# A change to a kernel

A Trainium2 kernel in raw Bass. Each change is traced through the code before it is run; then its result is given, and at the end why.

## The inputs

From the reference program:

~~~python
D_MODEL = 1024
BATCH = 1
SEQ = 256
DEPTH = 1
GRID_W = 64
CTX_LEN = 256
CHUNK = 128
RET_HEADS = 4
RET_DK = 128
RET_DV = 128
ML_HEADS = 4
ML_DH = 128
RET_W = RET_HEADS * RET_DK
RET_VW = RET_HEADS * RET_DV
ML_W = ML_HEADS * ML_DH
N_ML_GATES = 4 * ML_HEADS
FFN_HIDDEN = -((-8 * D_MODEL) // (3 * 256)) * 256
ROPE_BASE = 10000.0
EPS = 1e-6
IN_WIDTHS = (RET_W, RET_W, RET_VW, RET_VW, ML_W, ML_W, ML_W, ML_W, N_ML_GATES, D_MODEL, D_MODEL)
IN_COLS = sum(IN_WIDTHS)
DEPTH_2 = 2
NORM_EPS = 1e-6
NEG_INF = -1e30
A_HEADS = 8
A_KV_HEADS = 2
A_HEAD_DIM = 64
WINDOW = 128
A_BLOCK = 128
B_WIDTH = 512
B_GROUPS = 4
B_CHUNK = 128
C_HEADS = 8
C_Q_LORA = 384
C_KV_LORA = 256
C_NOPE = 64
C_ROPE = 32
C_V = 64
C_BLOCK = 128
D_WIDTH = 512
D_CONV = 3
N_EXPERTS = 16
EXPERT_FF = 1024
EC_FACTOR = 2
A_Q_W = A_HEADS * A_HEAD_DIM
A_KV_W = A_KV_HEADS * A_HEAD_DIM
EVEN_CTX_COLS = 2 * A_KV_W
EVEN_IN = EVEN_CTX_COLS + A_Q_W + 2 * B_WIDTH
EVEN_OUT = A_Q_W + B_WIDTH
def setup_inputs(seed=0):
    out = dict(first_inputs(seed))
    for name, value in second_inputs(seed + 1).items():
        if name != "x":
            out[name + "_2"] = value
    return out
def setup_inputs(seed=0):
    import zlib
    import numpy as np
    out = dict(_drawn_inputs(seed))
    spreads = {}
    factors = {'norm1_gain': 4.389,
     'norm2_gain': 7.098,
     'mod_b_2': 3.621,
     'norm2_g_2': 3.657,
     'ev_sink_2': 8.0,
     'ev_sgu_norm_g_2': 5.561,
     'ev_sgu_b_2': 2.891,
     'od_q_norm_g_2': 8.0,
     'od_w_uq_2': 2.916,
     'od_kv_norm_g_2': 8.0}
    for name, (base, spread) in spreads.items():
        noise = np.random.default_rng([zlib.crc32(name.encode()), seed]).standard_normal(out[name].shape)
        drawn = base * np.exp(spread * noise) if base else spread * noise
        out[name] = jnp.asarray(drawn.astype(out[name].dtype))
    for name, factor in factors.items():
        out[name] = (out[name] * factor).astype(out[name].dtype)
    return out
~~~

## The kernel

This version passes the check below. Parts that the changes do not touch are left out, as marked.

~~~python
from contextlib import ExitStack
import concourse.bass as bass
import numpy as np
from concourse import mybir
F32 = mybir.dt.float32
ACT = mybir.ActivationFunctionType
ALU = mybir.AluOpType
AX = mybir.AxisListType.X
P = 128
D = 1024
KD = D // P
N = 256
TC = N // P
HEADS = 4
FFN = 2816
KF = FFN // P
EPS = 1e-6
SLOTS = 6
E = 16
CAP = 32
FF = 1024
AH = 8
BIG = -1e30
DEPTH2 = 2
HD_SCALE = float(P) ** -0.5
C_ID, C_LE, C_GE, C_ONE, C_SWAP, C_SEL, C_IOTA, C_END = 0, 128, 256, 384, 512, 640, 644, 676
R_TS, R_ST, R_T1, R_TR, R_COS, R_SIN, R_SF, R_SB, R_END = 0, 256, 512, 768, 1024, 1280, 1536, 1538, 1540
M_COS, M_SIN, M_SWAP, M_HI, M_LO, M_END = 0, 256, 512, 640, 768, 896
V_BADA, V_BM = 0, 48
V_N1, V_N2, V_FG, V_C, V_CC = 144, 152, 160, 168, 176
V_M1, V_M2, V_FG2, V_C2, V_CC2 = 184, 200, 216, 224, 232
V_EVB, V_KV, V_QN, V_CONV, V_END = 240, 244, 246, 249, 261
V_TILES = -(-V_END // P)
def rope_table(per_head, heads):
    half = per_head // 2
    nf = per_head // 4
    inv = (10000.0 ** (-np.arange(nf, dtype=np.float32) / np.float32(nf))).astype(np.float32)
    rows = (np.arange(N) // 64).astype(np.float32)
    cols = (np.arange(N) % 64).astype(np.float32)
    ang = np.concatenate([rows[:, None] * inv, cols[:, None] * inv], axis=1).astype(np.float32)
    cos, sin = np.cos(ang).T.astype(np.float32), np.sin(ang).T.astype(np.float32)
    assert cos.shape[0] == half
    return (np.tile(np.concatenate([cos, cos]), (heads, 1)),
            np.tile(np.concatenate([-sin, sin]), (heads, 1)))
def swap_matrix(size, per_head, start=0):
    m = np.zeros((P, P), np.float32)
    half = per_head // 2
    for i in range(start, size):
        o = (i - start) % per_head
        m[i + half if o < half else i - half, i] = 1.0
    return m
# ... lines 52 to 84 left out
    def __init__(self, banks, filled, drained):
        self.banks, self.filled, self.drained = banks, filled, drained
        self.number = {}
    def new(self, job):
        assert job not in self.number, job
        self.number[job] = len(self.number)
        return self.at(job)[1]
    def at(self, job):
        n = self.number[job]
        return n % 8, n // 8 + 1
    def bank(self, job):
        return self.banks[:, self.at(job)[0], :]
    def is_free(self, job):
        b, turn = self.at(job)
        return self.drained[b], turn - 1
    def fills(self, job):
        return self.filled[self.at(job)[0]], 1
    def is_filled(self, job):
        b, turn = self.at(job)
        return self.filled[b], turn
    def is_drained(self, job):
        b, turn = self.at(job)
        return self.drained[b], turn
class Lane:
    def __init__(self, jobs, own, flag):
        self.jobs, self.own, self.flag = jobs, own, flag
        self.n, self.raised, self.last = 0, {}, None
    def steps(self):
        self.n += 1
        self.last = (self.own, self.n)
        return self.own, 1
    def raises(self, name):
        self.raised[name] = self.raised.get(name, 0) + 1
        self.last = (self.flag(name), self.raised[name])
        return self.flag(name), 1
    def frees(self, job):
        self.last = self.jobs.is_drained(job)
        return self.last[0], 1
def two_blocks(nc, t, out):
    with ExitStack() as ctx:
        def sb(name, cols):
            return ctx.enter_context(nc.sbuf_tensor(name, [P, cols], F32))
        semaphores = {}
        def flag(name):
            if name not in semaphores:
                semaphores[name] = ctx.enter_context(nc.semaphore(name))
            return semaphores[name]
        ring = ctx.enter_context(nc.sbuf_tensor("ring", [P, SLOTS, 4096], F32))
        arena = sb("arena", 16384)
        xT = ctx.enter_context(nc.sbuf_tensor("xT", [P, KD, N], F32))
        cT = ctx.enter_context(nc.sbuf_tensor("cT", [P, KD, N], F32))
        hT = ctx.enter_context(nc.sbuf_tensor("hT", [P, 2, KD, N], F32))
        const = sb("const", C_END)
        phase = sb("phase", R_END)
        vec = sb("vec", V_END)
        mod = ctx.enter_context(nc.sbuf_tensor("mod", [P, 3, 48, 2], F32))
        sil_c = ctx.enter_context(nc.sbuf_tensor("sil_c", [P, KD, 32], F32))
        modrow = sb("modrow", 512)
        small = sb("small", 232)
        banks = ctx.enter_context(nc.psum_tensor("banks", [P, 8, 512], F32))
        def carve(at, *shape):
            n = int(np.prod(shape))
            assert at + n <= 16384, (at, shape)
            v = arena[:, at:at + n]
            if len(shape) == 1:
                return v
            names = "abcd"[:len(shape)]
            return v.rearrange(f"p ({' '.join(names)}) -> p {' '.join(names)}",
                               **dict(zip(names[1:], shape[1:])))
        ident = const[:, C_ID:C_ID + P]
# ... lines 155 to 191 left out
        gcols = ctx.enter_context(nc.sbuf_tensor("gcols", [P, 4, 32 + HEADS], F32))
        wcols = ctx.enter_context(nc.sbuf_tensor("wcols", [P, TC, 32 + HEADS], F32))
# ... lines 194 to 208 left out
        e_o = carve(7168, 4, 512)
# ... lines 210 to 219 left out
        o_o = carve(8192, TC, 512)
        o_p, o_pT = carve(9216, 2, 512), carve(10240, 2, 4, P)
        o_cat = hctx
        tokens_of = carve(8192, 4, D)
        y_of = [carve(8192, 4, D), hT[:].rearrange("p a b c -> p (a b c)").rearrange("p (g n) -> p g n", g=4)]
        GT = [carve(12288, 4, N), carve(13312, 4, N)]
# ... lines 226 to 240 left out
        def rows_of(w, c0, width):
            return w.rearrange("(k p) n -> p k n", p=P)[:, :, c0:c0 + width]
        def block_of(name, *parts):
            blocks.append((name, parts))
        def w8(name, w, c0, width):
            block_of(name, (0, (KD, width), rows_of(w, c0, width)))
# ... lines 247 to 298 left out
        jobs = Jobs(banks, filled, drained)
        arrived = [flag(f"weights_in_slot_{s}") for s in range(SLOTS)]
        XJ = 7
# ... lines 302 to 317 left out
        A_TILES = [(0, c, h) for c in range(TC) for h in range(AH)]
        C_TILES = [(1, c, h) for c in range(TC) for h in range(AH)]
        EVEN_TILES, ODD_TILES = A_TILES + C_TILES, A_TILES
        MODS = ([("a", b) for b in range(12)] + [("b", b) for b in range(12)] + [("c", b) for b in range(12)])
        MODL = {"a": 0, "b": 1, "c": 2}
        @block.tensor
        def _(eng):
            mm = nc.tensor.matmul
            def arrives(name):
                return arrived[index[name] % SLOTS], landed[name]
            def slot(name, width):
                return ring[:, index[name] % SLOTS, 0:4096 // width * width].rearrange("p (k n) -> p k n", n=width)
            def used(name, job):
                last_job[name] = job
            def turn(job, pieces):
                o = jobs.bank(job)
                for at, src in pieces:
                    k = src.shape[0]
                    m = src.shape[1]
                    ins = nc.tensor.transpose(o[0:m, at:at + k], src, ident[0:k, 0:k])
                return ins
# ... lines 339 to 352 left out
            def mod_cols(l, b):
                eng.wait_ge(*jobs.is_drained(f"mod_{l}{b}"))
                job = f"modT_{l}{b}"
                if jobs.new(job) > 1:
                    eng.wait_ge(*jobs.is_free(job))
                o = jobs.bank(job)
                c0 = C_SEL + (0 if l == "a" else 2)
                for c in range(4):
                    ins = mm(o[:, 2 * c:2 * c + 2], modrow[:, P * c:P * c + P], const[:, c0:c0 + 2],
                             start=True, stop=True)
                ins.then_inc(*jobs.fills(job))
            pending = []
            def mods(l, b):
                if pending:
                    mod_cols(*pending.pop())
                mod_rows(l, b)
                pending.append((l, b))
            def mods_end():
                while pending:
                    mod_cols(*pending.pop())
            def sum_squares(tag, s):
                if jobs.new(f"{tag}_ss{s}") > 1:
                    eng.wait_ge(*jobs.is_free(f"{tag}_ss{s}"))
                o = jobs.bank(f"{tag}_ss{s}")
                for k in range(KD):
                    if k % 2 == 0:
                        sum_squares.n += 1
                        eng.wait_ge(flag("squares"), sum_squares.n)
                    ins = mm(o[:, 0:N], ones, hT[:, s, k, :], start=(k == 0), stop=(k == KD - 1))
                ins.then_inc(*jobs.fills(f"{tag}_ss{s}"))
            sum_squares.n = 0
            def project(pieces):
                for dst, terms in pieces:
                    for i, (a, b) in enumerate(terms):
                        ins = mm(dst, a, b, start=(i == 0), stop=(i == len(terms) - 1))
                return ins
            def token_major(o, s, c, w):
                return [(o[:, :], [(hT[:, s, k, P * c:P * c + P], w[:, k, :]) for k in range(KD)])]
# ... lines 391 to 501 left out
            def ret_scores(h):
                job = f"rs{h}"
                if jobs.new(job) > 1:
                    eng.wait_ge(*jobs.is_free(job))
                o = jobs.bank(job)
                project([(o[:, N * s:N * s + N], [(rkT[:, h, P * s:P * s + P], rqT[:, h, :])])
                                 for s in range(TC)]).then_inc(*jobs.fills(job))
# ... lines 509 to 645 left out
            def attention(tag, tiles, scores, values):
                T = len(tiles)
                for i in range(T + 3):
                    if i < T:
                        s, c, h = tiles[i]
                        job = f"{tag}_s{i}"
                        if jobs.new(job) > 1:
                            eng.wait_ge(*jobs.is_free(job))
                        o = jobs.bank(job)
                        a, b = scores(s, c, h)
                        masked = tag == "ea" and s == 0
                        ins = mm(o[:, 0:b.shape[-1]], a, b, start=True, stop=not masked, skip_group_check=True)
                        if masked:
                            at, m = ((P, M_HI), (0, M_LO))[c]
                            ins = mm(o[:, at:at + P], ident, phase[:, m:m + P], start=False, stop=True,
                                     skip_group_check=True)
                        ins.then_inc(*jobs.fills(job))
                    if 2 <= i < T + 2:
                        j = i - 2
                        kc = 4 if tiles[j][0] == 0 else 2
                        eng.wait_ge(*jobs.is_drained(f"{tag}_s{j}"))
                        if jobs.new(f"{tag}_t{j}") > 1:
                            eng.wait_ge(*jobs.is_free(f"{tag}_t{j}"))
                        turn(f"{tag}_t{j}", [(P * q, att_p[:, j % 2, P * q:P * q + P]) for q in range(kc)]).then_inc(*jobs.fills(f"{tag}_t{j}"))
                    if i >= 3:
                        j = i - 3
                        s, c, h = tiles[j]
                        eng.wait_ge(*jobs.is_drained(f"{tag}_t{j}"))
                        job = f"{tag}_o{j}"
                        if jobs.new(job) > 1:
                            eng.wait_ge(*jobs.is_free(job))
                        o = jobs.bank(job)
                        kc = range(4) if s == 0 else range(2)
                        project([(o[:, 0:64], [(att_pT[:, j % 2, q, :], values(s, q, h)) for q in kc])]).then_inc(*jobs.fills(job))
                    if tag == "ea" and i % 3 == 1:
                        mods("c", i // 3)
                mods_end()
# ... lines 683 to 743 left out
            def e_scores(s, c, h):
                r = 64 * (h // 4)
                return (e_q[r:r + 64, h % 4, N * s + P * c:N * s + P * c + P],
                        e_k[r:r + 64, N * s:512])
# ... lines 748 to 780 left out
            def routed(l, streams, hname):
# ... lines 782 to 791 left out
                project([(o[:, E * (2 * s + c):E * (2 * s + c) + E],
                                  [(hT[:, s, k, P * c:P * c + P], rws[l][:, k, :]) for k in range(KD)])
                                 for s in streams for c in range(TC)]).then_inc(*jobs.fills(job))
                for s in streams:
                    for c in range(TC):
                        for a in range(2):
                            if jobs.new(f"th{l}{s}{c}{a}") > 1:
                                eng.wait_ge(*jobs.is_free(f"th{l}{s}{c}{a}"))
                            turn(f"th{l}{s}{c}{a}", [(P * j, hT[:, s, 4 * a + j, P * c:P * c + P]) for j in range(4)]).then_inc(*jobs.fills(f"th{l}{s}{c}{a}"))
                eng.wait_ge(flag("affinities"), l + 1)
                if jobs.new(f"at{l}") > 1:
                    eng.wait_ge(*jobs.is_free(f"at{l}"))
                turn(f"at{l}", [(P * c, affp[:, c, :]) for c in range(TC)]).then_inc(*jobs.fills(f"at{l}"))
                eng.wait_ge(flag("chosen"), l + 1)
                if jobs.new(f"mk{l}") > 1:
# ... lines 807 to 811 left out
                    eng.wait_ge(*jobs.is_free(job))
                o = jobs.bank(job)
                project([(o[:, 0:48], [(tri_le, mt[:, 0, :])]),
                                 (o[:, 48:96], [(ones, mt[:, 0, :]), (tri_le, mt[:, 1, :])])]).then_inc(*jobs.fills(job))
                for s in streams:
                    eng.wait_ge(flag("selection"), sum(len(q) for q in ([0, 1], [0])[:l]) + s + 1)
                    for k in range(KD):
                        job = f"ga{l}{s}{k}"
                        if jobs.new(job) > 1:
                            eng.wait_ge(*jobs.is_free(job))
                        o = jobs.bank(job)
                        project([(o[:, :], [(tokens_of[:, 2 * s + c, P * k:P * k + P], sel_of[2 * s][:, c, :])
                                                    for c in range(TC)])]).then_inc(*jobs.fills(job))
                for s in streams:
                    eng.wait_ge(flag("weighted"), sum(len(q) for q in ([0, 1], [0])[:l]) + s + 1)
                    for g in range(0, 4, 2):
                        if jobs.new(f"GT{l}{s}{g}") > 1:
# ... lines 829 to 831 left out
            def experts(l, G):
                M = P // G
                W = FF // G
# ... lines 835 to 837 left out
                with eng.Fori(0, 4) as g4:
                    for i in range(4):
                        e = g4 * 4 + i
                        def stage_in(which):
                            for half in range(2):
                                j = 2 * which + half
                                eng.wait_ge(arrived[at[j]], g4 * 64 + (16 * i + base[j]))
                                yield half, ring[:, at[j], :].rearrange("p (k n) -> p k n", n=FF)
                        eng.wait_ge(flag("expert_tokens"), g4 * 4 + (E * l + i + 1))
# ... lines 847 to 869 left out
            def combine(l, streams):
                eng.wait_ge(flag("y_by_act"), E * (l + 1))
                eng.wait_ge(flag("y_by_dve"), E * (l + 1))
                for s in streams:
                    for n in range(4):
                        job = f"cb{l}{s}{n}"
                        if jobs.new(job) > 1:
                            eng.wait_ge(*jobs.is_free(job))
                        o = jobs.bank(job)
                        project([(o[:, N * j:N * j + N],
                                          [(y_of[s][:, g, P * (2 * n + j):P * (2 * n + j) + P], GT[s][:, g, :])
                                           for g in range(4)]) for j in range(2)]).then_inc(*jobs.fills(job))
# ... lines 882 to 1025 left out
        def _(eng):
            def load(i):
                name, parts = blocks[i]
                for off, (a, w), src in parts:
                    dst = ring[:, i % SLOTS, 0:a * w].rearrange("p (a w) -> p a w", w=w)
                    eng.dma_start(dst[:, :, off:off + src.shape[2]], src).then_inc(arrived[i % SLOTS], 16)
            def release(i):
                if i >= SLOTS:
                    eng.wait_ge(*jobs.is_filled(last_job[blocks[i - SLOTS][0]]))
# ... lines 1035 to 1068 left out
                def part(e, j):
                    w, half = parts[j]
                    src = t[w][l][bass.ds(e, 1)] if not isinstance(e, int) else t[w][l][e:e + 1]
                    src = src.rearrange("a (k p) n -> p (a k) n", p=P)[:, 4 * half:4 * half + 4, :]
                    s = (first + j) % SLOTS
                    eng.dma_start(ring[:, s, :].rearrange("p (k n) -> p k n", n=FF), src).then_inc(arrived[s], 16)
# ... lines 1075 to 1083 left out
            def after_experts(l, lo, hi, done):
                for i in range(lo, hi):
                    j = i - first_experts[l] - 6 * E
                    if j < SLOTS:
                        eng.wait_ge(flag("experts_pe"), XJ * E * (l + 1) - XJ + done[j])
                    else:
                        release(i)
                    load(i)
            done = experts(0)
            eng.wait_ge(flag("att_out_even"), 1)
            eng.dma_start(phase[:, 0:M_END], t["const_odd"]).then_inc(flag("odd_consts_in"), 16)
            after_experts(0, index["ock"], first_experts[1], done)
            experts(1)
# ... lines 1097 to 1101 left out
        def flat(a):
            names = "abcd"[:len(a.shape) - 1]
            return a.rearrange(f"p {' '.join(names)} -> p ({' '.join(names)})") if len(names) > 1 else a
        def columns(a, n):
            return a.unsqueeze(2).broadcast_to((a.shape[0], a.shape[1], n))
        def over(a, n):
            return a.unsqueeze(1).broadcast_to((a.shape[0], n, a.shape[1]))
        def shift_of(L, which, c, k):
            return mod[:, L, KD * which + k, c:c + 1]
        x_junk = carve(15648, P)
        def x_slots(l):
            return carve(0, E, KD, CAP * (2 - l))
        @block.scalar
        def _(eng):
            act = Lane(jobs, flag("act_done"), flag)
            A = nc.scalar.activation
            def mod_copy(l, b):
                eng.wait_ge(*jobs.is_filled(f"mod_{l}{b}"))
                o = jobs.bank(f"mod_{l}{b}")
                A(modrow[:], o[:, :], ACT.Copy).then_inc(*act.frees(f"mod_{l}{b}"))
            def squares(s, src, residuals=None):
                eng.wait_ge(*act.last)
                for a in range(4):
                    for job in (residuals[a] if residuals else ()):
                        eng.wait_ge(*jobs.is_drained(job))
                    A(hT[:, s, 2 * a:2 * a + 2], src[:, 2 * a:2 * a + 2], ACT.Square).then_inc(*act.raises("squares"))
            def stds(tag, s, width=N, n=D):
                eng.wait_ge(*jobs.is_filled(f"{tag}_ss{s}"))
                o = jobs.bank(f"{tag}_ss{s}")
                eng.wait_ge(*act.last)
                A(o[:, 0:width], o[:, 0:width], ACT.Sqrt, scale=1.0 / n, bias=eps).then_inc(*act.raises("std"))
            def affine(tag, s, L, c, which, hname):
                eng.wait_ge(*jobs.is_drained(f"{tag}_ss{s}"))
                for k in range(KD // 2):
                    ins = A(hT[:, s, k, :], hT[:, s, k, :], ACT.Identity, scale=gainA[:, s, k:k + 1],
                            bias=shift_of(L, which, c, k))
                ins.then_inc(*act.raises(hname))
            eng.wait_ge(flag("small_set"), 1)
            eng.wait_ge(*jobs.is_drained(f"vec{V_TILES - 1}"))
# ... lines 1141 to 1143 left out
            for a in range(4):
                eng.wait_ge(*jobs.is_filled(f"xt0{a}"))
                o = jobs.bank(f"xt0{a}")
                A(xT[:, 2 * a:2 * a + 2, :], o[:, :].rearrange("p (b n) -> p b n", b=2), ACT.Copy).then_inc(*act.frees(f"xt0{a}"))
            for a in range(4):
                eng.wait_ge(*jobs.is_drained(f"xt1{a}"))
# ... lines 1150 to 1156 left out
            affine("n1", 0, 0, 0, 0, "h1_0")
            def log_sigmoid_part(dst, x, flagged):
                eng.wait_ge(*act.last)
                A(dst, x, ACT.Abs).then_inc(*act.steps())
                eng.wait_ge(*act.last)
                A(dst, dst, ACT.Exp, scale=-1.0).then_inc(*act.steps())
                eng.wait_ge(*act.last)
                A(dst, dst, ACT.Ln, bias=ones[0:dst.shape[0], 0:1]).then_inc(*act.raises(flagged))
            eng.wait_ge(flag("decay_in"), 16)
            log_sigmoid_part(segs[:, 0:8], lg, "log1p")
# ... lines 1167 to 1169 left out
            for i, s in enumerate((1, 0)):
# ... lines 1171 to 1176 left out
                else:
                    A(rG[0:64, :], rG[0:64, :], ACT.Exp, scale=-1.0).then_inc(*act.raises("row_exp"))
            for n, dst in (("rk", rkT), ("rv", rv), ("mk", mkT), ("mv", mv)):
                for c in range(TC):
# ... lines 1181 to 1230 left out
            def ml_exps(h):
                if h >= 2:
                    eng.wait_ge(*jobs.is_filled(f"mo{h - 2}1"))
                for d in range(2):
                    job = f"cr{h}{d}"
                    eng.wait_ge(*jobs.is_filled(job))
                    o = jobs.bank(job)
                    eng.wait_ge(flag("ml_w"), 2 * h + d + 1)
                    A(q_ml[:, h % 2, d, :], o[:, 0:N], ACT.Exp, scale=-1.0,
                                bias=mc_rep[:, 32 * d + h:32 * d + h + 1]).then_inc(*act.frees(job))
                    A(p_ml[:, h % 2, d, :], p_ml[:, h % 2, d, :], ACT.Exp, scale=-1.0).then_inc(*act.raises("ml_weighted"))
            def ml_abs(h):
                for c in range(TC):
                    eng.wait_ge(*jobs.is_filled(f"mo{h}{c}"))
                    o = jobs.bank(f"mo{h}{c}")
                    eng.wait_ge(*act.last)
                    A(dn[:, (2 * h + c) % 4, :], o[:, 0:258].rearrange("p (d n) -> p d n", d=2)[:, :, P],
                               ACT.Abs).then_inc(*act.raises("abs_den"))
# ... lines 1249 to 1303 left out
            def attention(tag, tiles, p, pT, scale, with_sink):
                T = len(tiles)
                for i in range(T + 3):
                    if 2 <= i < T + 2:
                        j = i - 2
                        eng.wait_ge(*jobs.is_filled(f"{tag}_t{j}"))
                        o = jobs.bank(f"{tag}_t{j}")
                        kc = 4 if tiles[j][0] == 0 else 2
                        if j >= 2:
                            eng.wait_ge(*jobs.is_filled(f"{tag}_o{j - 2}"))
                        A(pT[:, j % 2, 0:kc, :], o[:, 0:P * kc].rearrange("p (k n) -> p k n", n=P), ACT.Copy).then_inc(*act.frees(f"{tag}_t{j}"))
                    if i < T:
                        s, c, h = tiles[i]
                        w = 512 if s == 0 else N
                        eng.wait_ge(*jobs.is_filled(f"{tag}_s{i}"))
                        o = jobs.bank(f"{tag}_s{i}")
                        if i >= 2:
                            eng.wait_ge(*jobs.is_filled(f"{tag}_t{i - 2}"))
                        eng.wait_ge(flag(f"neg_max_{tag}"), i + 1)
                        if with_sink:
                            A(att[:, i % 8, 3:4], sink[:, h:h + 1], ACT.Exp, bias=att[:, i % 8, 1:2]).then_inc(*act.steps())
                        A(p[:, i % 2, 0:w], o[:, 0:w], ACT.Exp, bias=att[:, i % 8, 1:2], scale=scale,
                                    accum_out=att[:, i % 8, 2:3]).then_inc(*act.frees(f"{tag}_s{i}"))
                    if tag == "ea" and i % 3 == 1:
                        mod_copy("c", i // 3)
# ... lines 1329 to 1332 left out
            o = jobs.bank("e_k")
            A(e_k, o[:, :], ACT.Copy).then_inc(*act.frees("e_k"))
            for j in range(4):
                eng.wait_ge(*jobs.is_filled(f"e_q{j}"))
                o = jobs.bank(f"e_q{j}")
                A(e_q[:, j, :], o[:, :], ACT.Copy).then_inc(*act.frees(f"e_q{j}"))
            for c in range(4):
                eng.wait_ge(*jobs.is_filled(f"eu{c}"))
# ... lines 1341 to 1347 left out
            eng.wait_ge(*act.last)
            A(lnst[:, :, 2], lnst[:, :, 2], ACT.Sqrt, scale=1.0 / 512, bias=eps).then_inc(*act.raises("sgu_std"))
            eng.wait_ge(flag("sink_in"), 16)
            attention("ea", EVEN_TILES, e_p, e_pT, 64.0 ** -0.5, True)
            for c in range(4):
                eng.wait_ge(*jobs.is_filled(f"ect{c}0"))
                o = jobs.bank(f"ect{c}0")
                A(e_cat[:, 0:4, P * c:P * c + P], o[:, :].rearrange("p (j n) -> p j n", n=P), ACT.Copy).then_inc(*act.frees(f"ect{c}0"))
            def routed(l, streams, tag, L, hname, residuals):
                for s in streams:
# ... lines 1358 to 1360 left out
                for s in streams:
                    affine(tag, s, L, s, 3, f"{hname}_{s}")
                eng.wait_ge(flag("logits"), l + 1)
                eng.wait_ge(*act.last)
                A(logit[:, 0:32 * len(streams)], logit[:, 0:32 * len(streams)], ACT.Exp).then_inc(*act.raises("router_exp"))
                for s in streams:
                    for c in range(TC):
                        eng.wait_ge(*jobs.is_filled(f"th{l}{s}{c}1"))
                        o = jobs.bank(f"th{l}{s}{c}1")
                        A(tokens_of[:, 2 * s + c, 512:1024], o[:, :], ACT.Copy).then_inc(*act.frees(f"th{l}{s}{c}1"))
                for s in streams:
                    for k in range(1, KD, 2):
                        eng.wait_ge(*jobs.is_filled(f"ga{l}{s}{k}"))
                        o = jobs.bank(f"ga{l}{s}{k}")
                        A(x_slots(l)[:, :, k, CAP * s:CAP * s + CAP], o[:, :].rearrange("p (e m) -> p e m", e=E), ACT.Copy).then_inc(*act.frees(f"ga{l}{s}{k}"))
            def experts(l, G):
                W = FF // G
                eng.wait_ge(flag("expert_tokens"), E * l + 1)
                with eng.Fori(0, 4) as g4:
                    for i in range(4):
# ... lines 1381 to 1383 left out
                        eng.wait_ge(flag("experts_pe"), n + 5)
                        A(x_gT[:, 0:W], banks[:, 2, 0:W], ACT.Copy).then_inc(flag("expert_gatedT"), 1)
                        eng.wait_ge(flag("experts_pe"), n + 7)
                        for q in range(G // 2):
# ... lines 1388 to 1405 left out
            for j in range(2):
                eng.wait_ge(*jobs.is_filled(f"ock{j}"))
                o = jobs.bank(f"ock{j}")
                A(o_ckv[:, j, :], o[:, :], ACT.Copy).then_inc(*act.frees(f"ock{j}"))
            eng.wait_ge(*jobs.is_filled("okr"))
            o = jobs.bank("okr")
            A(o_kr[64:96, :], o[64:96, :], ACT.Copy).then_inc(*act.frees("okr"))
            eng.wait_ge(*act.last)
            A(o_sq[:], o_ckv[:], ACT.Square).then_inc(*act.raises("sq_kv"))
            for j in range(3):
                eng.wait_ge(*jobs.is_filled(f"ocq{j}"))
                o = jobs.bank(f"ocq{j}")
                A(o_cq[:, j, :], o[:, 0:N], ACT.Copy).then_inc(*act.frees(f"ocq{j}"))
            for n, dst in (("ogb", o_gb), ("ogc", o_gc), ("ohh", o_hh)):
                for a in range(2):
# ... lines 1421 to 1441 left out
            for a in range(4):
                eng.wait_ge(*jobs.is_filled(f"oq{a}"))
                o = jobs.bank(f"oq{a}")
                A(flat(o_q[0:96, 2 * a:2 * a + 2, :]), o[0:96, :], ACT.Copy).then_inc(*act.frees(f"oq{a}"))
            eng.wait_ge(flag("q_normed"), 1)
            eng.wait_ge(*jobs.is_filled("oq3"))
            attention("oa", ODD_TILES, o_p, o_pT, 96.0 ** -0.5, False)
            for c in range(TC):
                eng.wait_ge(*jobs.is_filled(f"oct{c}"))
                o = jobs.bank(f"oct{c}")
                A(o_cat[:, 0:4, P * c:P * c + P], o[:, :].rearrange("p (j n) -> p j n", n=P), ACT.Copy).then_inc(*act.frees(f"oct{c}"))
            routed(1, (0,), "r1", 2, "h6", [[f"oo{a}"] for a in range(4)])
            experts(1, 4)
# ... lines 1455 to 1460 left out
            for c in range(TC):
                eng.wait_ge(*jobs.is_filled(f"out{c}0"))
                o = jobs.bank(f"out{c}0")
                A(stage[0][:, c, 0:512], o[:, :], ACT.Copy).then_inc(*act.frees(f"out{c}0"))
        @block.vector
        def _(eng):
            dve = Lane(jobs, flag("dve_done"), flag)
            V = nc.vector
            TT, TS, STT = V.tensor_tensor, V.tensor_scalar, V.scalar_tensor_tensor
            stds_seen = [0]
            def mod_evac(l, b):
                eng.wait_ge(*jobs.is_filled(f"modT_{l}{b}"))
                o = jobs.bank(f"modT_{l}{b}")
                v = V_BADA + 4 * b if l == "a" else V_BM + 48 * (MODL[l] - 1) + 4 * b
                eng.wait_ge(*dve.last)
                TT(mod[:, MODL[l], 4 * b:4 * b + 4, :], o[:, 0:8].rearrange("p (c s) -> p c s", s=2),
                             columns(vec[:, v:v + 4], 2), ALU.add).then_inc(*dve.frees(f"modT_{l}{b}"))
            def std_ready():
                stds_seen[0] += 1
                eng.wait_ge(flag("std"), stds_seen[0])
            def gains(s, L, c, which, gain):
                eng.wait_ge(*dve.last)
                STT(gainA[:, s, :], mod[:, L, KD * which:KD * which + KD, c], 1.0, vec[:, gain:gain + KD], ALU.add, ALU.mult).then_inc(*dve.steps())
            def normalise(tag, s, src, dst):
                std_ready()
                eng.wait_ge(*jobs.is_filled(f"{tag}_ss{s}"))
                o = jobs.bank(f"{tag}_ss{s}")
                eng.wait_ge(*dve.last)
                V.reciprocal(o[:, 0:N], o[:, 0:N]).then_inc(*dve.steps())
                eng.wait_ge(*dve.last)
                TT(dst, src[:], over(o[:, 0:N], KD), ALU.mult).then_inc(*dve.frees(f"{tag}_ss{s}"))
            def affine(s, L, c, which, hname):
                eng.wait_ge(*dve.last)
                for k in range(KD // 2, KD):
                    ins = TS(hT[:, s, k, :], hT[:, s, k, :], gainA[:, s, k:k + 1], shift_of(L, which, c, k),
                             ALU.mult, ALU.add)
                ins.then_inc(*dve.raises(hname))
            def residual(job, x, n0, L, which, c):
                eng.wait_ge(*jobs.is_filled(job))
                o = jobs.bank(job)
                for j in range(2):
                    ins = STT(x[:, n0 + j, :], o[:, N * j:N * j + N], mod[:, L, KD * which + n0 + j, c:c + 1],
                              x[:, n0 + j, :], ALU.mult, ALU.add)
                ins.then_inc(*dve.frees(job))
            def raise_after(name):
                eng.wait_ge(*dve.last)
                V.tensor_copy(small[:, 225:226], eps).then_inc(*dve.raises(name))
# ... lines 1508 to 1539 left out
            def fwd(a):
                return a[0:32, :]
            def bwd(a):
                return a[32:64, ::-1]
# ... lines 1544 to 1562 left out
            def unflip(dst, src):
                eng.wait_ge(*dve.last)
                V.tensor_copy(dst[0:32, :], fwd(src)).then_inc(*dve.steps())
                eng.wait_ge(*dve.last)
                V.tensor_copy(dst[32:64, :], bwd(src)).then_inc(*dve.steps())
# ... lines 1568 to 1607 left out
            def ctx_keys(m, c):
                job = f"c_{('rk', 'mk')[m]}{c}"
                eng.wait_ge(*jobs.is_filled(job))
                o = jobs.bank(job)
                for d in range(2):
                    w = src_ret[:, d, c, :] if m == 0 else wcols[:, c, 32 * d:32 * d + 4]
                    ins = TT(k_src[m][d][:, c, :].rearrange("p (h n) -> p h n", h=HEADS),
                             o[:, :].rearrange("p (h n) -> p h n", h=HEADS), columns(w, P), ALU.mult)
                ins.then_inc(*dve.frees(job))
# ... lines 1617 to 1747 left out
            for b in range(KD):
                eng.wait_ge(*jobs.is_filled(f"fo{b}"))
                o = jobs.bank(f"fo{b}")
                STT(xT[:, b, :], o[:, 0:N], mod[:, 0, 40 + b, 0:1], xT[:, b, :], ALU.mult, ALU.add).then_inc(*dve.frees(f"fo{b}"))
                if b == 0:
                    mod_evac("b", 11)
                if b == 3:
                    gains(1, 1, 1, 1, V_M1)
                    normalise("e1", 1, cT, hT[:, 1])
                    affine(1, 1, 1, 0, "h3_1_v")
            normalise("nf", 0, xT, xT[:])
            def attention(tag, tiles, scale, with_sink, dst):
                T = len(tiles)
                for i in range(T + 4):
                    if i < T:
                        s, c, h = tiles[i]
                        eng.wait_ge(*jobs.is_filled(f"{tag}_s{i}"))
                        o = jobs.bank(f"{tag}_s{i}")
                        w = 512 if s == 0 else N
                        a = att[:, i % 8, :]
                        eng.wait_ge(*dve.last)
                        V.tensor_reduce(a[:, 0:1], o[:, 0:w], AX, ALU.max).then_inc(*dve.steps())
                        eng.wait_ge(*dve.last)
                        if with_sink:
                            TS(a[:, 1:2], a[:, 0:1], -scale, neg_sink[:, h:h + 1], ALU.mult, ALU.min).then_inc(*dve.raises(f"neg_max_{tag}"))
                        else:
                            TS(a[:, 1:2], a[:, 0:1], -scale, None, ALU.mult).then_inc(*dve.raises(f"neg_max_{tag}"))
                    if i >= 4:
                        j = i - 4
                        s, c, h = tiles[j]
                        a = att[:, j % 8, :]
                        eng.wait_ge(*jobs.is_drained(f"{tag}_s{j}"))
                        if with_sink:
                            eng.wait_ge(*dve.last)
                            TT(a[:, 2:3], a[:, 2:3], a[:, 3:4], ALU.add).then_inc(*dve.steps())
                        eng.wait_ge(*dve.last)
                        V.reciprocal(a[:, 0:1], a[:, 2:3]).then_inc(*dve.steps())
                        eng.wait_ge(*jobs.is_filled(f"{tag}_o{j}"))
                        o = jobs.bank(f"{tag}_o{j}")
                        eng.wait_ge(*dve.last)
                        TS(dst[:, 2 * s + c, 64 * h:64 * h + 64], o[:, 0:64], a[:, 0:1], None, ALU.mult).then_inc(*dve.frees(f"{tag}_o{j}"))
                    if tag == "ea" and i % 3 == 1 and i > 1:
                        mod_evac("c", i // 3 - 1)
                if tag == "ea":
                    mod_evac("c", 11)
# ... lines 1793 to 1803 left out
            def rope_sum(job, x, j, count, name, rows=slice(0, P)):
                eng.wait_ge(*jobs.is_filled(job))
                o = jobs.bank(job)[rows, 0:N * j]
                if j == 2:
                    o2 = o.rearrange("p (j n) -> p j n", j=2)
                    eng.wait_ge(*dve.last)
                    TT(o2, o2, over(sinA[rows, :], 2), ALU.mult).then_inc(*dve.steps())
                else:
                    eng.wait_ge(*dve.last)
                    TT(o, o, sinA[rows, :], ALU.mult).then_inc(*dve.steps())
                    o2 = o
                eng.wait_ge(flag(f"cos_{name}"), count)
                eng.wait_ge(*dve.last)
                TT(x, x, o2, ALU.add).then_inc(*dve.frees(job))
                raise_after(f"rope_{name}")
            rope_sum("esw0", e_k[:, 0:N], 1, 1, "even")
# ... lines 1820 to 1823 left out
            eng.wait_ge(*dve.last)
            TS(lnst[:, :, 1], lnst[:, :, 0], -1.0 / 512, None, ALU.mult).then_inc(*dve.steps())
            for c in range(4):
                eng.wait_ge(*dve.last)
                TS(e_w[:, c, :], e_w[:, c, :], lnst[:, c, 1:2], None, ALU.add).then_inc(*dve.steps())
                eng.wait_ge(*dve.last)
                STT(e_cat[:, 0, :], e_w[:, c, :], 1.0, e_w[:, c, :], ALU.mult, ALU.mult, accum_out=lnst[:, c, 2:3]).then_inc(*dve.steps())
# ... lines 1831 to 1834 left out
            for c in range(4):
                eng.wait_ge(*dve.last)
                STT(e_w[:, c, :], e_w[:, c, :], lnst[:, c, 3:4], e_gain, ALU.mult, ALU.mult).then_inc(*dve.raises("sgu_v"))
            eng.wait_ge(flag("sink_in"), 16)
            eng.wait_ge(*dve.last)
            TS(neg_sink, sink, -1.0, None, ALU.mult).then_inc(*dve.steps())
            attention("ea", EVEN_TILES, 64.0 ** -0.5, True, e_o)
            raise_after("att_out_even")
            for c in range(4):
                eng.wait_ge(*jobs.is_filled(f"em{c}"))
                o = jobs.bank(f"em{c}")
                for g in range(4):
                    u = e_u[:, c, P * g:P * g + P]
# ... lines 1848 to 1860 left out
            def routed(l, streams, tag, L):
# ... lines 1862 to 1870 left out
                grouped = lambda a: a.rearrange("p (g e) -> p g e", e=E)
                mxr = rt4[:, 0, 0:2 * ns]
                eng.wait_ge(*dve.last)
                V.tensor_reduce(mxr, grouped(o[:, 0:m]), AX, ALU.max).then_inc(*dve.steps())
                eng.wait_ge(*dve.last)
                TT(grouped(logit[:, 0:m]), grouped(o[:, 0:m]), columns(mxr, E), ALU.subtract).then_inc(*dve.frees(f"rt{l}"))
                eng.wait_ge(*dve.last)
                V.memset(affp[:], 0.0).then_inc(*dve.steps())
                raise_after("logits")
                eng.wait_ge(flag("router_exp"), l + 1)
                eng.wait_ge(*dve.last)
                V.tensor_reduce(mxr, grouped(logit[:, 0:m]), AX, ALU.add).then_inc(*dve.steps())
                eng.wait_ge(*dve.last)
                V.reciprocal(mxr, mxr).then_inc(*dve.steps())
                affs = aff.rearrange("p s c e -> p (s c) e")
                eng.wait_ge(*dve.last)
                TT(affs[:, 0:2 * ns, :], grouped(logit[:, 0:m]), columns(mxr, E), ALU.mult).then_inc(*dve.steps())
                for s in streams:
                    eng.wait_ge(*dve.last)
                    V.tensor_copy(affp[:, :, 32 * s:32 * s + E], aff[:, s, :, :]).then_inc(*dve.steps())
                raise_after("affinities")
                for s in streams:
                    for c in range(TC):
                        eng.wait_ge(*jobs.is_filled(f"th{l}{s}{c}0"))
                        o = jobs.bank(f"th{l}{s}{c}0")
                        V.tensor_copy(tokens_of[:, 2 * s + c, 0:512], o[:, :]).then_inc(*dve.frees(f"th{l}{s}{c}0"))
                eng.wait_ge(*jobs.is_filled(f"at{l}"))
                o = jobs.bank(f"at{l}")
                eng.wait_ge(*dve.last)
                V.tensor_copy(aw[0:48, :], o[0:48, 0:N]).then_inc(*dve.frees(f"at{l}"))
                for r in range(CAP // 8):
                    eng.wait_ge(*dve.last)
# ... lines 1903 to 1905 left out
                eng.wait_ge(*dve.last)
                TS(mk[0:48, :], aw[0:48, :], -1.0, None, ALU.is_equal).then_inc(*dve.raises("chosen"))
                eng.wait_ge(*jobs.is_filled(f"mk{l}"))
                o = jobs.bank(f"mk{l}")
# ... lines 1910 to 1915 left out
                for s in streams:
                    for c in range(TC):
                        S = sel_of[2 * s][:, c, :].rearrange("p (e m) -> p e m", e=E)
                        eng.wait_ge(*dve.last)
                        TT(S, over(iota, E), columns(pm[:, c, 32 * s:32 * s + E], CAP), ALU.is_equal).then_inc(*dve.steps())
                    raise_after("selection")
                for s in streams:
                    for c in range(TC):
                        S = sel_of[2 * s][:, c, :].rearrange("p (e m) -> p e m", e=E)
                        G = sel_of[2 * s + 1][:, c, :].rearrange("p (e m) -> p e m", e=E)
# ... lines 1926 to 1940 left out
            def experts(l, G):
                W = FF // G
# ... lines 1943 to 1959 left out
            def combine(l, streams, L):
                for s in streams:
                    for n in range(4):
                        residual(f"cb{l}{s}{n}", (xT, cT)[s], 2 * n, L, 5, s)
# ... lines 1964 to 2001 left out
            eng.wait_ge(*dve.last)
            TT(o_kr[64:96, 0:N], o_kr[64:96, 0:N], o[64:96, 0:N], ALU.add).then_inc(*dve.frees("osk"))
            raise_after("kr_roped")
            eng.wait_ge(*dve.last)
            V.tensor_copy(o_k[64:96, 0:4, :], over(o_kr[64:96, :], 4)).then_inc(*dve.steps())
            raise_after("kr_copied")
            for a in range(4):
                rope_sum(f"osq{a}", o_q[0:96, 2 * a:2 * a + 2, :], 2, a + 1, "odd", slice(0, 96))
            attention("oa", ODD_TILES, 96.0 ** -0.5, False, o_o)
            raise_after("att_out_odd")
            for a in range(4):
                residual(f"oo{a}", xT, 2 * a, 2, 2, 0)
            routed(1, (0,), "r1", 2)
            experts(1, 4)
            combine(1, (0,), 2)
# ... lines 2017 to 2022 left out
        def _(eng):
            pool = Lane(jobs, flag("pool_done"), flag)
            G = nc.gpsimd
# ... lines 2026 to 2045 left out
            for i, (n, x) in enumerate((("rk", rkT), ("rq", rqT))):
                if n == "rq":
                    eng.wait_ge(flag("decays"), 1)
                    left, right = decay[:, :, 0:P], decay[:, :, 3 * P:4 * P]
                    eng.wait_ge(*pool.last)
                    G.tensor_tensor(left, left, over(tri_le, HEADS), ALU.mult).then_inc(*pool.steps())
                    eng.wait_ge(*pool.last)
                    G.tensor_tensor(right, right, over(tri_ge, HEADS), ALU.mult).then_inc(*pool.steps())
                    eng.wait_ge(*pool.last)
                    G.tensor_tensor(left, left, right, ALU.add).then_inc(*pool.steps())
                    eng.wait_ge(*pool.last)
                    G.tensor_copy(right, left).then_inc(*pool.raises("decays_whole"))
# ... lines 2058 to 2088 left out
            def chosen_tokens(l):
# ... lines 2090 to 2093 left out
                M = CAP * (2 - l)
# ... lines 2095 to 2134 left out
_INS = ["x", "c", "ctx", "c_ctx", "w_ada", "b_ada", "norm1_gain", "norm2_gain", "w_in", "mlstm_gate_bias",
# ... lines 2136 to 2139 left out
def kernel(**inputs):
# ... lines 2141 to 2146 left out
    for name, a in named.items():
        arrays[f"in_{name}_dram"] = a
        t[name] = nc.dram_tensor(f"in_{name}_dram", a.shape, mybir.dt.from_np(a.dtype), kind="ExternalInput").ap()
    out = nc.dram_tensor("out_0_dram", (1, N, D), F32, kind="ExternalOutput").ap()
# ... lines 2151 to 2154 left out
~~~

## The check

Each version is built for the chip and then run in the instruction-level simulator with its race detector on. The run must end, and the outputs must be finite and agree with the reference within bounds. A version can fail by a data race, a semaphore race, a deadlock, NaN or inf, wrong values, a read of memory that it has not written, or a refusal by the build. The simulator fills memory that was never written with NaN and refuses most reads of bytes that still belong to an earlier tile.

## Change 1, to the kernel above

~~~diff
--- before.py
+++ after.py
@@ -653,13 +653,7 @@
                             eng.wait_ge(*jobs.is_free(job))
                         o = jobs.bank(job)
                         a, b = scores(s, c, h)
-                        masked = tag == "ea" and s == 0
-                        ins = mm(o[:, 0:b.shape[-1]], a, b, start=True, stop=not masked, skip_group_check=True)
-                        if masked:
-                            at, m = ((P, M_HI), (0, M_LO))[c]
-                            ins = mm(o[:, at:at + P], ident, phase[:, m:m + P], start=False, stop=True,
-                                     skip_group_check=True)
-                        ins.then_inc(*jobs.fills(job))
+                        mm(o[:, 0:b.shape[-1]], a, b, start=True, stop=True).then_inc(*jobs.fills(job))
                     if 2 <= i < T + 2:
                         j = i - 2
                         kc = 4 if tiles[j][0] == 0 else 2
@@ -815,6 +809,9 @@
                                  (o[:, 48:96], [(ones, mt[:, 0, :]), (tri_le, mt[:, 1, :])])]).then_inc(*jobs.fills(job))
                 for s in streams:
                     eng.wait_ge(flag("selection"), sum(len(q) for q in ([0, 1], [0])[:l]) + s + 1)
+                    for c in range(TC):
+                        for a in range(2):
+                            eng.wait_ge(*jobs.is_drained(f"th{l}{s}{c}{a}"))
                     for k in range(KD):
                         job = f"ga{l}{s}{k}"
                         if jobs.new(job) > 1:
@@ -1125,13 +1122,15 @@
                     for job in (residuals[a] if residuals else ()):
                         eng.wait_ge(*jobs.is_drained(job))
                     A(hT[:, s, 2 * a:2 * a + 2], src[:, 2 * a:2 * a + 2], ACT.Square).then_inc(*act.raises("squares"))
+            norm_of = {}
             def stds(tag, s, width=N, n=D):
+                norm_of[tag, s] = len(norm_of) + 1
                 eng.wait_ge(*jobs.is_filled(f"{tag}_ss{s}"))
                 o = jobs.bank(f"{tag}_ss{s}")
                 eng.wait_ge(*act.last)
                 A(o[:, 0:width], o[:, 0:width], ACT.Sqrt, scale=1.0 / n, bias=eps).then_inc(*act.raises("std"))
             def affine(tag, s, L, c, which, hname):
-                eng.wait_ge(*jobs.is_drained(f"{tag}_ss{s}"))
+                eng.wait_ge(flag("first_normed"), norm_of[tag, s])
                 for k in range(KD // 2):
                     ins = A(hT[:, s, k, :], hT[:, s, k, :], ACT.Identity, scale=gainA[:, s, k:k + 1],
                             bias=shift_of(L, which, c, k))
@@ -1365,9 +1364,11 @@
                 A(logit[:, 0:32 * len(streams)], logit[:, 0:32 * len(streams)], ACT.Exp).then_inc(*act.raises("router_exp"))
                 for s in streams:
                     for c in range(TC):
-                        eng.wait_ge(*jobs.is_filled(f"th{l}{s}{c}1"))
-                        o = jobs.bank(f"th{l}{s}{c}1")
-                        A(tokens_of[:, 2 * s + c, 512:1024], o[:, :], ACT.Copy).then_inc(*act.frees(f"th{l}{s}{c}1"))
+                        for a in range(2):
+                            eng.wait_ge(*jobs.is_filled(f"th{l}{s}{c}{a}"))
+                            o = jobs.bank(f"th{l}{s}{c}{a}")
+                            A(tokens_of[:, 2 * s + c, 512 * a:512 * a + 512], o[:, :],
+                              ACT.Copy).then_inc(*act.frees(f"th{l}{s}{c}{a}"))
                 for s in streams:
                     for k in range(1, KD, 2):
                         eng.wait_ge(*jobs.is_filled(f"ga{l}{s}{k}"))
@@ -1488,7 +1489,8 @@
                 eng.wait_ge(*dve.last)
                 V.reciprocal(o[:, 0:N], o[:, 0:N]).then_inc(*dve.steps())
                 eng.wait_ge(*dve.last)
-                TT(dst, src[:], over(o[:, 0:N], KD), ALU.mult).then_inc(*dve.frees(f"{tag}_ss{s}"))
+                TT(dst[:, 0:4], src[:, 0:4], over(o[:, 0:N], 4), ALU.mult).then_inc(*dve.raises("first_normed"))
+                TT(dst[:, 4:8], src[:, 4:8], over(o[:, 0:N], 4), ALU.mult).then_inc(*dve.frees(f"{tag}_ss{s}"))
             def affine(s, L, c, which, hname):
                 eng.wait_ge(*dve.last)
                 for k in range(KD // 2, KD):
@@ -1756,7 +1758,7 @@
                     normalise("e1", 1, cT, hT[:, 1])
                     affine(1, 1, 1, 0, "h3_1_v")
             normalise("nf", 0, xT, xT[:])
-            def attention(tag, tiles, scale, with_sink, dst):
+            def attention(tag, tiles, scale, mask, with_sink, dst):
                 T = len(tiles)
                 for i in range(T + 4):
                     if i < T:
@@ -1765,6 +1767,10 @@
                         o = jobs.bank(f"{tag}_s{i}")
                         w = 512 if s == 0 else N
                         a = att[:, i % 8, :]
+                        if mask and s == 0:
+                            at, m = mask[c]
+                            eng.wait_ge(*dve.last)
+                            TT(o[:, at:at + P], o[:, at:at + P], m, ALU.add).then_inc(*dve.steps())
                         eng.wait_ge(*dve.last)
                         V.tensor_reduce(a[:, 0:1], o[:, 0:w], AX, ALU.max).then_inc(*dve.steps())
                         eng.wait_ge(*dve.last)
@@ -1838,7 +1844,8 @@
             eng.wait_ge(flag("sink_in"), 16)
             eng.wait_ge(*dve.last)
             TS(neg_sink, sink, -1.0, None, ALU.mult).then_inc(*dve.steps())
-            attention("ea", EVEN_TILES, 64.0 ** -0.5, True, e_o)
+            attention("ea", EVEN_TILES, 64.0 ** -0.5,
+                      [(P, phase[:, M_HI:M_HI + P]), (0, phase[:, M_LO:M_LO + P])], True, e_o)
             raise_after("att_out_even")
             for c in range(4):
                 eng.wait_ge(*jobs.is_filled(f"em{c}"))
@@ -1874,9 +1881,9 @@
                 V.tensor_reduce(mxr, grouped(o[:, 0:m]), AX, ALU.max).then_inc(*dve.steps())
                 eng.wait_ge(*dve.last)
                 TT(grouped(logit[:, 0:m]), grouped(o[:, 0:m]), columns(mxr, E), ALU.subtract).then_inc(*dve.frees(f"rt{l}"))
+                raise_after("logits")
                 eng.wait_ge(*dve.last)
                 V.memset(affp[:], 0.0).then_inc(*dve.steps())
-                raise_after("logits")
                 eng.wait_ge(flag("router_exp"), l + 1)
                 eng.wait_ge(*dve.last)
                 V.tensor_reduce(mxr, grouped(logit[:, 0:m]), AX, ALU.add).then_inc(*dve.steps())
@@ -1889,11 +1896,6 @@
                     eng.wait_ge(*dve.last)
                     V.tensor_copy(affp[:, :, 32 * s:32 * s + E], aff[:, s, :, :]).then_inc(*dve.steps())
                 raise_after("affinities")
-                for s in streams:
-                    for c in range(TC):
-                        eng.wait_ge(*jobs.is_filled(f"th{l}{s}{c}0"))
-                        o = jobs.bank(f"th{l}{s}{c}0")
-                        V.tensor_copy(tokens_of[:, 2 * s + c, 0:512], o[:, :]).then_inc(*dve.frees(f"th{l}{s}{c}0"))
                 eng.wait_ge(*jobs.is_filled(f"at{l}"))
                 o = jobs.bank(f"at{l}")
                 eng.wait_ge(*dve.last)
@@ -2007,7 +2009,7 @@
             raise_after("kr_copied")
             for a in range(4):
                 rope_sum(f"osq{a}", o_q[0:96, 2 * a:2 * a + 2, :], 2, a + 1, "odd", slice(0, 96))
-            attention("oa", ODD_TILES, 96.0 ** -0.5, False, o_o)
+            attention("oa", ODD_TILES, 96.0 ** -0.5, None, False, o_o)
             raise_after("att_out_odd")
             for a in range(4):
                 residual(f"oo{a}", xT, 2 * a, 2, 2, 0)
~~~

### Trace

1. The diff, hunk by hunk.
 - PE `attention`: the mask matmul of `ident` and `phase` into `{tag}_s{i}` goes; one matmul with `stop=True` fills the job.
 - PE `routed`: before the `ga` jobs, waits on the drained count of `th{l}{s}{c}{a}`, 4 per stream.
 - ACT `stds`/`affine`: new dict `norm_of`; `affine` waits on `first_normed` at `norm_of[tag, s]` instead of the bank's drained count.
 - ACT `routed`: copies both halves (a = 0, 1) of `tokens_of`.
 - DVE `normalise`: one TT over 8 k-blocks becomes two over 4; the first raises `first_normed`, the second frees the bank.
 - DVE `attention`: a `mask` argument; TT adds `phase` columns to the score bank. Both calls are altered.
 - DVE `routed`: `raise_after("logits")` moves ahead of `V.memset(affp[:], 0.0)`; the copies of `th…0` go.

2. Mask arithmetic. For "ea" with s = 0, c = 0 the old pair was `(P, M_HI)`, for c = 1 `(0, M_LO)`. The new list is `[(P, phase[:, M_HI:M_HI + P]), (0, phase[:, M_LO:M_LO + P])]`, indexed by c. Slices are 640:768 and 768:896, bank columns 128:256 and 0:128. The mask is added before `scale` in both forms, since the exponent applies scale later. The values agree.

3. Mask order. DVE waits on `is_filled(f"{tag}_s{i}")`, adds, steps, waits on `dve.last`, then reduces. ACT waits for `neg_max_ea` at i + 1, raised after the reduction, before reading the bank. At tile 0, tile 7 and tile 15 the order is the same; tiles 16 to 31 have s = 1 and skip the add. In "oa", mask is None. The operands are fp32, one from PSUM and one from SBUF, with an fp32 output in PSUM; the Trainium skill on PSUM allows one tensor input from PSUM and 4-byte writes. No TensorE write aims at that bank before it is drained.

4. Could `phase` be overwritten under DVE's new read? The queue that loads `const_odd` first waits on `att_out_even`, raised by DVE after its `attention` and a wait on `dve.last`. That closes the overwrite. The first arrival of the even table on DVE is in omitted lines around the rope code; DVE's `rope_sum` with `sinA` runs before attention, but the exact load wait is not printed.

5. Token copies. ACT now drains all eight in that order, columns 0:512 for a = 0 and 512:1024 for a = 1. No DVE drain of these jobs remains, so each is freed once. Is there a cycle? DVE raises `logits`, ACT performs the exponent and raises `router_exp`, DVE goes on to `affinities`. ACT needs only fills that PE issues before waiting on `affinities`. No cycle arises.

6. Does PE read `tokens_of` early? `tokens_of` is 8192:12288. The `ga` matmuls come after waits on all four th jobs of the stream. A reused th bank, such as the one taken by `at0`, already demanded its th drain through `is_free`, so a later drain cannot be mistaken for it. ACT writes `x_slots` at 0:8192, beside but not over the tokens. Earlier DVE and PE use of e_o (7168:9216) and o_o (8192:9216) precedes the residuals, norm and logits. These writes are ordered.

7. `logits` before the memset. `raise_after` waits on `dve.last`, which is the TT writing `logit`. ACT then touches `logit`; the memset touches `affp`, and DVE's copies into `affp` wait on the chain. PE reads it after `affinities`. Closed.

8. Split normalise. The first TT writes k = 0..3 and the ACT affine covers `range(KD // 2)`, also k = 0..3. The second TT writes 4..7, and DVE's affine waits on `dve.last`, its drain, before 4..7. `gains` completes before the reciprocal by the wait on `dve.last`, so `gainA` is ready for ACT. For "nf" the halves are in place elementwise and disjoint. The data order is sound if the count waited on is right.

9. Is the count right? `norm_of[tag, s] = len(norm_of) + 1` grows once for every `stds` call. `first_normed` grows once for every `normalise` call. For the first call, "n1" style, the count is 1 against 1. While every `stds` is answered by a `normalise`, the middle trips also match: k against k, because `std_ready` already follows ACT's order.

10. Is every `stds` answered by `normalise`? Its signature is `stds(tag, s, width=N, n=D)`, with `scale=1.0 / n` and `o[:, 0:width]`. `normalise` handles only `o[:, 0:N]` and exactly 8 k-blocks, the case N = 256, n = 1024. The odd block has norms of other sizes: `o_ckv` is 2 blocks of 512 columns (n = 256), and `o_cq` is 3 blocks of 256 (n = 384), with gains V_KV and V_QN. The parameters of `stds` fit just these: width 512 with n = 256, and width 256 with n = 384. On DVE, `std_ready` is kept apart from `normalise`, as such direct users need. The callers fall in omitted lines, so this is a strong inference and not a printed call.

11. The count followed to the end. Let m be the full-width norms before "r1". With the two latent norms through `stds`, ACT records "r1" as m + 3. DVE's `normalise` for "r1" raises `first_normed` only to m + 1; the latent norms do not raise it, as the flag is raised solely in the changed line of `normalise`. In `routed(1, (0,), "r1", ...)` the ACT affine waits for m + 3. The only further normalisation is the final one, whose squares come from ACT behind this wait. PE waits for h6 and DVE for the router's fills, so all stand still. Norms of the first block with n ≠ D through `stds` would stop it earlier still.

12. Weighing. Mask, token copies and the memset move are ordered; the even table's load wait is not printed. The one count that disagrees is `norm_of` against `first_normed`: if any narrow norm uses `stds`, which its parameters imply, a wait exceeds every possible increment on every schedule. The forecast is a hang, with the unseen `stds` callers as the remaining doubt; if there were none, the riskiest access would be ACT's early affine, closed by the split at k = 4.

Verdict before the run: it deadlocks (chance of passing: 23 in 100).

### Result

The version passed the check.

## Why change 1 passed

A near version failed with a data race:

~~~text
RaceCondition: Single-core race (core 0)
READ(arena) without proper synchronization with prior op WRITE(arena) which is Activation instruction #536, but this READ is only synchronized with Activation instructions through #535.
Prior Instruction I-6257 : ACT Activation wait:S[psum_filled_3]>=61 out=[dt.float32@arena_set+8192:[[16384, 128], [1, 512]]] in=[dt.float32@banks_set+1536:[[4096, 128], [1, 512]], 0, 1, 0] func=ActivationFunctionType.Copy  update:S[psum_drained_3]++1
[cut]
~~~

From that version to this one:

~~~diff
--- before.py
+++ after.py
@@ -810,4 +810,7 @@
                 for s in streams:
                     eng.wait_ge(flag("selection"), sum(len(q) for q in ([0, 1], [0])[:l]) + s + 1)
+                    for c in range(TC):
+                        for a in range(2):
+                            eng.wait_ge(*jobs.is_drained(f"th{l}{s}{c}{a}"))
                     for k in range(KD):
                         job = f"ga{l}{s}{k}"
~~~

Moving the `th…0` copies to ACT removed the order that DVE gave: it used to make them before raising `selection`. The added `eng.wait_ge(*jobs.is_drained(f"th{l}{s}{c}{a}"))` restores it before PE's `ga` matmuls read `tokens_of`. The near version lacks only this loop.

Its message names an ACT copy from bank 3 (`banks_set+1536`) into `arena_set+8192`, 512 wide: `tokens_of[:, 0, 0:512]`, so s = 0, c = 0, a = 0. The reader is not named; likely it is the first `ga` matmul. Instruction #535 is likely the router's exponent, known to PE through `router_exp` and `selection`. The copy after it, #536, is not covered.

The layer is likely l = 1. For l = 0 the eight `th` jobs use every bank, so `at0` reuses the first one and waits for its drain. For l = 1 only four `th` jobs exist. `at1`, `mk1`, the job of the `tri_le` sums and the first `ga` job then take the other four banks, if the omitted lines hold no further job, so no `is_free` before the first read covers that copy. The rule is from the code and the message: `selection` carries DVE's progress, and ACT's only as far as DVE waited for it.

On a chip. No chip run of this version is shown, and a pass in the simulator leaves that open.

The trace in hindsight. Step 10 went wrong, and step 11 built the hang on it: "The parameters of `stds` fit just these". Optional parameters were taken as proof that the latent norms call `stds`. They are not call sites. The printed SGU norm bypasses it, issuing `ACT.Sqrt, scale=1.0 / 512` itself with `act.raises("sgu_std")`, so a narrow norm need not enter `norm_of`. The pass means that no wait exceeded the `first_normed` increments; how the latent norms take their root is not shown. The second fault claimed, an earlier stop in the first block, is absent too.

Step 6 did find the line that decides the near version, the four drained waits per stream. It took bank reuse from `at0` alone and never counted l = 1, where four `th` jobs leave `at1` on another bank and the added waits are what orders the first read. Step 12 then named the ACT affine, not this read, as the riskiest access.

To carry over. When copies move from the engine whose flag gates the reader to another engine, check that the reader waits on the new writer, and count bank reuse for every layer before counting it as protection. Do not count a semaphore's waits from a helper's optional parameters.
